# A change to a kernel

A Trainium2 kernel in raw Bass. Each change is traced through the code before it is run; then its result is given, and at the end why.

## The inputs

From the reference program:

~~~python
D_MODEL = 1024
BATCH = 1
SEQ = 1024
DEPTH = 2
GRID_W = 64
CTX_LEN = 256
ROPE_THETA = 10000.0
Q_BLOCK = 128
EPS = 1e-6
HALF_WIDTH = D_MODEL // 2
A_HEAD_DIM = 64
A_HEADS = HALF_WIDTH // A_HEAD_DIM
A_KV_HEADS = 2
A_WIDTH = A_HEADS * A_HEAD_DIM
A_KV_WIDTH = A_KV_HEADS * A_HEAD_DIM
B_HEAD_DIM = 128
B_HEADS = HALF_WIDTH // B_HEAD_DIM
B_WIDTH = B_HEADS * B_HEAD_DIM
B_CONV = 3
B_CHUNK = 128
IN_EVEN = A_WIDTH + 2 * A_KV_WIDTH + 4 * B_WIDTH + 4 * B_HEADS
MIX_EVEN = A_WIDTH + B_WIDTH
C_HEAD_DIM = 64
C_V_DIM = 2 * C_HEAD_DIM
C_HEADS = HALF_WIDTH // C_V_DIM
C_WIDTH = C_HEADS * C_V_DIM
D_HEADS = 4
D_Q_LORA = 256
D_KV_LORA = 128
D_NOPE = 64
D_ROPE = 32
D_V_DIM = HALF_WIDTH // D_HEADS
D_WIDTH = D_HEADS * D_V_DIM
IN_ODD = 3 * C_WIDTH + D_Q_LORA + D_KV_LORA + D_ROPE
MIX_ODD = C_WIDTH + D_WIDTH
N_EXPERTS = 32
N_GROUPS = 4
TOP_K = 2
D_EXPERT = 512
MOE_BLOCK = 128
kernel_name = "hybrid_gqa_mlstm_diffattn_mla_moe_prefix_dit"
~~~

The reference program's inputs, by name, type and shape:

~~~text
x: float32 [1, 1024, 1024]
c: float32 [1, 1024]
ctx: float32 [1, 256, 1024]
c_ctx: float32 [1024]
w_ada: float32 [2, 1024, 6144]
b_ada: float32 [2, 6144]
g_mix: float32 [2, 1024]
g_ffn: float32 [2, 1024]
e_w_in: float32 [1, 1024, 2832]
e_w_out: float32 [1, 1024, 1024]
e_g_q: float32 [1, 64]
e_g_k: float32 [1, 64]
e_conv_w: float32 [1, 3, 1024]
e_conv_b: float32 [1, 1024]
e_b_gates: float32 [1, 16]
e_g_h: float32 [1, 512]
o_w_in: float32 [1, 1024, 1952]
o_w_out: float32 [1, 1024, 1024]
o_g_qc: float32 [1, 64]
o_g_kc: float32 [1, 64]
o_lam: float32 [1, 4, 64]
o_g_sub: float32 [1, 128]
o_g_cq: float32 [1, 256]
o_w_uq: float32 [1, 256, 384]
o_g_ckv: float32 [1, 128]
o_w_ukv: float32 [1, 128, 768]
o_g_qd: float32 [1, 96]
o_g_kd: float32 [1, 96]
w_router: float32 [1024, 32]
b_router: float32 [32]
w1: float32 [2, 32, 1024, 512]
w3: float32 [2, 32, 1024, 512]
w2: float32 [2, 32, 512, 1024]
~~~

## The kernel

This version passes the check below. Parts that the changes do not touch are left out, as marked.

~~~python
# ... lines 1 to 3 stand in the diff
from concourse import mybir
F32 = mybir.dt.float32
I32 = mybir.dt.int32
U32 = mybir.dt.uint32
F32R = mybir.dt.float32r
ALU = mybir.AluOpType
ACT = mybir.ActivationFunctionType
AX = mybir.AxisListType
P = 128
D = 1024
KD = D // P
SEQ, CTX = 1024, 256
T = SEQ + CTX
# ... lines 17 to 22 left out
BH, BD = 4, 128
# ... lines 24 to 27 left out
DK = DN + DR
CW = CH * CV
IN_ODD = 3 * CW + DQL + DKL + DR
# ... lines 31 to 37 stand in the diff
        self.sem, self.base, self.k = nc.alloc_semaphore(name), 0, 0
    def up(self, k=1):
        self.k += k
        return self.sem, k
    def now(self):
        return self.sem, self.base + self.k
    def turn(self, i, per):
        if i is None:
            return
        self.start = self.base + self.k if not hasattr(self, "start") or self.start is None else self.start
        self.base, self.k, self.per = self.start + i * per, 0, per
    def turned(self, turns):
        assert self.k == self.per, (self.k, self.per)
        self.base, self.k, self.start = self.start + turns * self.per, 0, None
# ... lines 52 to 56 left out
    for _ in range(3):
# ... lines 58 to 72 left out
def modulation(nc, g, A, L):
    NB = 4
    NCH = 2 * 6 * D // 512
    RING, LOW_RING = 4, 2
    with nc.cleanup_on_exit():
        last = nc.alloc_sbuf_tensor("wa_last", [P, KD * 512], F32)
# ... lines 79 to 83 left out
        th = nc.alloc_sbuf_tensor("th", [P, 2 * KD], F32)
        cs = nc.alloc_sbuf_tensor("cs", [P, 2, KD], F32)
        cs4 = nc.alloc_sbuf_tensor("cs4", [P, 4, KD], F32R)
        hi = nc.alloc_sbuf_tensor("wa_hi", [P, RING, 512], F32R)
        lo = nc.alloc_sbuf_tensor("wa_lo", [P, LOW_RING, 512], F32R)
        both = nc.alloc_sbuf_tensor("mod_both", [P, 2, 4, 2], F32)
# ... lines 90 to 96 left out
        w_in = [nc.alloc_semaphore(f"w_in{b}") for b in range(NB)]
# ... lines 98 to 100 left out
        used, hi_ready, lo_ready = (nc.alloc_semaphore("mod_" + n) for n in ("used", "hi_ready", "lo_ready"))
# ... lines 102 to 130 left out
            def _(pool):
                pool.dma_start(g.x_dram[0:CTX, :], A["ctx"].rearrange("b t d -> (b t) d")).then_inc(x_copied, 16)
                pool.dma_start(g.x_dram[CTX:T, :], A["x"].rearrange("b t d -> (b t) d")).then_inc(x_copied, 16)
                pool.wait_ge(x_copied, 32)
# ... lines 135 to 244 left out
    for first, second, op, at in ((cos, sin, ALU.subtract, 0), (sin, cos, ALU.add, 1)):
# ... lines 246 to 251 left out
def walk_tiles(eng, tile, c=None, per=0):
# ... lines 253 to 265 left out
    first = isinstance(i, int) and i == 0 and h == 0
    return first, final, final and h == 1, (i, 0) if h else (i - 1, 1), (i + 1, 0) if h else (i, 1)
def modulation_of(g, layer, i, h, k):
    kind = 1 if isinstance(i, int) and i == 0 else 0
# ... lines 270 to 277 left out
        hT = nc.alloc_sbuf_tensor("hT", [P, 2, KD, P], F32)
        S = Shared()
        qk = nc.alloc_sbuf_tensor("qk", [P, QK], F32)
        S.sq = nc.alloc_sbuf_tensor("sq", [P, QK], F32)
        S.nrm = nc.alloc_sbuf_tensor("nrm", [P, QK], F32)
        qkr = S.sq
        S.ra = nc.alloc_sbuf_tensor("ra", [P, AH + AKV, AD // 2], F32)
        S.rb = nc.alloc_sbuf_tensor("rb", [P, AH + AKV, AD // 2], F32)
        vo = nc.alloc_sbuf_tensor("vo", [P, 2 * BW], F32)
        S.ss = nc.alloc_sbuf_tensor("hn_ss", [P, 16], F32)
        S.r = nc.alloc_sbuf_tensor("hn_r", [P, 16], F32)
        S.s1 = nc.alloc_sbuf_tensor("hn_s1", [P, 16], F32)
        S.s2 = nc.alloc_sbuf_tensor("hn_s2", [P, 16], F32)
# ... lines 291 to 294 left out
        def s(name):
            return nc.alloc_semaphore("ep_" + name)
        x_sq, xh_ready = s("x_sq"), s("xh_ready")
        x_in = [s("x_in0"), s("x_in1")]
        t_done, h_act, h_dve = s("t_done"), s("h_act"), s("h_dve")
# ... lines 300 to 307 left out
            def _(sp):
                for h in range(2):
                    sp.dma_start(x[:, h, :], g.x_dram[h * P:(h + 1) * P, :]).then_inc(x_in[h], 16)
                with sp.Fori(0, PAIRS - 1) as j:
                    for h in range(2):
                        sp.wait_ge(t_done, j * 4 + 2 * h + 2)
                        sp.dma_start(x[:, h, :], g.x_dram[bass.ds(j * 256 + (2 + h) * P, P), :]).then_inc(x_in[h], 16)
            @block.gpsimd
            def _(pool):
                pool.memset(zeros[:, :], 0.0).then_inc(zeroed, 1)
                pool.wait_ge(zeroed, 1)
                rows = g.y_dram.rearrange("(b p) d -> p b d", p=P)
                for half in range(2):
                    pool.dma_start(rows[:, :, half * 512:(half + 1) * 512],
                                   zeros[:, :].unsqueeze(1).to_broadcast([P, MAXB, 512])).then_inc(filled, 16)
                pool.wait_ge(filled, 32)
# ... lines 324 to 499 left out
    def s(name):
        return nc.alloc_semaphore("ml_" + name)
# ... lines 502 to 674 left out
                def own():
                    dve.wait_ge(*c.now())
# ... lines 677 to 809 left out
    def s(name):
        return nc.alloc_semaphore(tag + name)
# ... lines 812 to 816 left out
        ps_t = nc.alloc_psum_tensor(tag + "ps_t", [P, 512], F32)
# ... lines 818 to 820 left out
        mixed, t_done, t_out, o_done, o_out = s("mixed"), s("t_done"), s("t_out"), s("o_done"), s("o_out")
        def walk(eng, visit, start=None, own=None, per_job=0):
# ... lines 823 to 940 left out
                def own():
                    dve.wait_ge(*c.now())
# ... lines 943 to 994 left out
        self.turns, self.ntiles, self.scale, self.jobs, self.stage = turns, ntiles, scale, jobs, stage
# ... lines 996 to 1014 left out
        mm = pe.matmul(ps[:, k * P:(k + 1) * P], col[:, k:k + 1].to_broadcast([P, P]), g.ident, start=True, stop=True)
# ... lines 1016 to 1019 left out
    def s(name):
        return nc.alloc_semaphore(tag + name)
# ... lines 1022 to 1024 left out
    for _, kind in tiles:
        if kind not in kinds:
# ... lines 1027 to 1031 left out
        rows = nc.alloc_sbuf_tensor(tag + "rows", [P, NROW, D], F32)
# ... lines 1033 to 1047 left out
        w_in = [s(f"w_in{n}") for n in range(4)]
# ... lines 1049 to 1085 left out
                def own():
                    pool.wait_ge(*pc.now())
# ... lines 1088 to 1203 left out
                def own():
                    dve.wait_ge(*c.now())
# ... lines 1206 to 1250 left out
    M.heads, M.rows = BH, L.hb[:, :, :]
# ... lines 1252 to 1261 left out
    def s(name):
        return nc.alloc_semaphore("op_" + name)
# ... lines 1264 to 1266 left out
        hT = nc.alloc_sbuf_tensor("op_hT", [P, 2, KD, P], F32)
        qk = nc.alloc_sbuf_tensor("op_qk", [P, QK], F32)
        S = Shared()
        S.sq, S.nrm, gains = L.spare[:, 0:QK], L.spare[:, QK:2 * QK], L.spare[:, 2 * QK:3 * QK]
        gqk = gains.rearrange("p (n d) -> p n d", d=CD)
        qkr = S.sq
        S.ra = nc.alloc_sbuf_tensor("op_ra", [P, NH, CD // 2], F32)
        S.rb = nc.alloc_sbuf_tensor("op_rb", [P, NH, CD // 2], F32)
        S.ss = nc.alloc_sbuf_tensor("op_ss", [P, 16], F32)
        S.r = nc.alloc_sbuf_tensor("op_r", [P, 16], F32)
        S.s1 = nc.alloc_sbuf_tensor("op_s1", [P, 16], F32)
        S.s2 = nc.alloc_sbuf_tensor("op_s2", [P, 16], F32)
# ... lines 1279 to 1281 left out
        w_in, x_sq, xh_ready, g_in = s("w_in"), s("x_sq"), s("xh_ready"), s("g_in")
        x_in = [s("x_in0"), s("x_in1")]
        t_done, h_act, h_dve = s("t_done"), s("h_act"), s("h_dve")
# ... lines 1285 to 1289 left out
            def _(sp):
                for k in range(KD):
                    sp.dma_start(w[:, k, :], A["o_w_in"][0, k * P:(k + 1) * P, :]).then_inc(w_in, 16)
                for name, (at, width) in GO.items():
                    src = A[name].rearrange("a b d -> a (b d)") if name == "o_lam" else A[name]
                    sp.dma_start(L.go[:, at:at + width], src.partition_broadcast(P)).then_inc(g_in, 16)
                for h in range(2):
                    sp.dma_start(x[:, h, :], g.x_dram[h * P:(h + 1) * P, :]).then_inc(x_in[h], 16)
                with sp.Fori(0, PAIRS - 1) as j:
                    for h in range(2):
                        sp.wait_ge(t_done, j * 4 + 2 * h + 2)
                        sp.dma_start(x[:, h, :], g.x_dram[bass.ds(j * 256 + (2 + h) * P, P), :]).then_inc(x_in[h], 16)
# ... lines 1302 to 1445 left out
    def s(name):
        return nc.alloc_semaphore("ol_" + name)
# ... lines 1448 to 1455 left out
        S = Shared()
        S.sq, S.nrm = L.spare[:, 0:2 * NH * DK], L.spare[:, 2 * NH * DK:4 * NH * DK]
        S.ra = nc.alloc_sbuf_tensor("ol_ra", [P, NH, DR // 2], F32)
        S.rb = nc.alloc_sbuf_tensor("ol_rb", [P, NH, DR // 2], F32)
        S.ss, S.r, S.s1, S.s2 = (nc.alloc_sbuf_tensor("ol_" + n, [P, 2 * NT], F32) for n in ("ss", "r", "s1", "s2"))
        e12 = nc.alloc_sbuf_tensor("ol_e12", [P, 2], F32)
        ps_t = nc.alloc_psum_tensor("ol_ps_t", [P, 512], F32)
        ps_u = nc.alloc_psum_tensor("ol_ps_u", [P, 3, 512], F32)
        ps_x = nc.alloc_psum_tensor("ol_ps_x", [P, 2, 2, 512], F32)
        c = Count(nc, "ol_dve_step")
        w_in, lam_sum, lam_exp = s("w_in"), s("lam_sum"), s("lam_exp")
        zs_ready, t_done, t_out, u_done, u_act, u_dve = s("zs_ready"), s("t_done"), s("t_out"), s("u_done"), s("u_act"), s("u_dve")
        qk_ready, x_done, x_act, x_dve = s("qk_ready"), s("x_done"), s("x_act"), s("x_dve")
        def walk(eng, turn, c=None, per=0):
            with eng.Fori(0, PAIRS - 1) as i:
                if c:
                    c.turn(i, per)
                turn(i, False)
            if c:
                c.turned(PAIRS - 1)
            turn(PAIRS - 1, True)
        with nc.Block() as block:
            @block.sync
            def _(sp):
                sp.dma_start(wuq[:, :, :], A["o_w_uq"][0].rearrange("(k p) n -> p k n", p=P)).then_inc(w_in, 16)
                sp.dma_start(wukv[:, :], A["o_w_ukv"][0]).then_inc(w_in, 16)
# ... lines 1482 to 1546 left out
                def own():
                    dve.wait_ge(*c.now())
# ... lines 1549 to 1631 left out
def odd_mix(g, A, L):
    M = Shared()
# ... lines 1634 to 1636 left out
    M.heads, M.rows = CH, L.cat[:, :, 0:CW]
# ... lines 1638 to 1642 left out
def route(nc, g, A, layer, R, nt):
    tag = f"rt{layer}_"
    n, m = nt * NE, nt * NG
    def s(name):
        return nc.alloc_semaphore(tag + name)
    with nc.cleanup_on_exit():
        def sb(name, cols, dt=F32):
# ... lines 1650 to 1664 stand in the diff
        consts, tok_ready, assigned, counted, placed, cleared, scattered, listed = (
            s("consts"), s("tok_ready"), s("assigned"), s("counted"), s("placed"), s("cleared"), s("scattered"), s("listed"))
        def ge(ap):
            return ap[:, 0:n].rearrange("p (a e) -> p a e", e=PER)
        def te(ap):
            return ap[:, 0:n].rearrange("p (t e) -> p t e", e=NE)
        with nc.Block() as block:
            @block.gpsimd
# ... lines 1673 to 1679 stand in the diff
                pool.wait_ge(tok_ready, 1)
                pool.wait_ge(cleared, 16)
                pool.wait_ge(placed, 1)
                for k in range(2 * nt):
                    pool.indirect_dma_start(out=R.list_dram, out_offset=bass.IndirectOffsetOnAxis(slot_i[:, k:k + 1].bitcast(U32), 0),
# ... lines 1685 to 1697 stand in the diff
                pe.matmul(ps_a[:, 0:n], g.consts[:, 2 * P:3 * P], tmp[:, 0:n], start=True, stop=True)
                pe.matmul(ps_b[:, 0:n], g.ones, tmp[:, 0:n], start=True, stop=True).then_inc(counted, 1)
            @block.vector
            def _(dve):
                def own():
# ... lines 1703 to 1709 stand in the diff
                    dve.tensor_reduce(top2, src3, AX.X, ALU.max).then_inc(*c.up())
                    own()
                    dve.tensor_tensor(one3, src3, top2.unsqueeze(2).to_broadcast(wide), ALU.is_equal).then_inc(*c.up())
                    own()
                    key3 = key[:, 0:groups * count].rearrange("p (a e) -> p a e", e=count)
                    dve.tensor_tensor(key3, one3, down[:, PER - count:PER].unsqueeze(1).to_broadcast(wide), ALU.mult).then_inc(*c.up())
                    own()
                    dve.tensor_reduce(best[:, 0:groups], key3, AX.X, ALU.max).then_inc(*c.up())
                    own()
                    dve.tensor_tensor(one3, key3, best[:, 0:groups].unsqueeze(2).to_broadcast(wide), ALU.is_equal).then_inc(*c.up())
# ... lines 1720 to 1741 left out
                for k in range(2):
                    dve.tensor_tensor(R.gate[:, 0:nt, k], gs[:, k * nt:(k + 1) * nt], gs[:, 3 * nt:4 * nt], ALU.mult).then_inc(*c.up())
                dve.wait_ge(counted, 1)
                dve.tensor_tensor(key[:, 0:n], ps_a[:, 0:n], tmp[:, 0:n], ALU.subtract).then_inc(*c.up())
                dve.memset(sel[:, 0:NE], 0.0).then_inc(*c.up())
                for t in range(1, nt):
                    own()
                    dve.tensor_tensor(sel[:, t * NE:(t + 1) * NE], sel[:, (t - 1) * NE:t * NE], ps_b[:, (t - 1) * NE:t * NE], ALU.add).then_inc(*c.up())
# ... lines 1750 to 1777 stand in the diff
                    own()
                    dve.tensor_tensor(te(one), te(one), te(key), ALU.mult).then_inc(*c.up())
# ... lines 1780 to 1786 stand in the diff
                own()
# ... lines 1788 to 1942 stand in the diff
        return nc.alloc_semaphore(tag + name)
    with nc.cleanup_on_exit():
        kinds = sorted({sec[2] for sec in M.sections})
        rows = nc.alloc_sbuf_tensor(tag + "rows", [P, len(kinds), D], F32)
        x = nc.alloc_sbuf_tensor(tag + "x", [P, 4, D], F32)
        y = nc.alloc_sbuf_tensor(tag + "y", [P, 4, 2, D], F32)
        ps = nc.alloc_psum_tensor(tag + "ps", [P, 2, D], F32)
# ... lines 1950 to 1952 left out
        pairs = []
        for count, tile0, kind in M.sections:
            pairs += [(tile0 + 2 * j, kind) for j in range(count)]
        with nc.Block() as block:
            @block.sync
            def _(sp):
                for n, (tile, kind) in enumerate(pairs):
                    for h in range(2):
                        b, use = 2 * (n % 2) + h, n // 2
                        if use:
                            sp.wait_ge(x_st[b], 16 * use)
                        sp.dma_start(x[:, b, :], M.x_rows(tile + h)).then_inc(x_in[b], 16)
            @block.gpsimd
            def _(pool):
                for n, (tile, kind) in enumerate(pairs):
                    for h in range(2):
                        b = 2 * (n % 2) + h
                        if n > 1:
                            pool.wait_ge(x_new, 2 * (n - 2) + h + 1)
                        for k in range(2):
                            pool.indirect_dma_start(out=y[:, b, k, :], out_offset=None, in_=R.y_dram,
                                                    in_offset=bass.IndirectOffsetOnAxis(R.dest[:, 2 * (tile + h) + k:2 * (tile + h) + k + 1].bitcast(U32), 0)).then_inc(y_in[b], 16)
            @block.tensor
            def _(pe):
                for n, kind in enumerate(kinds):
                    broadcast_rows(pe, g, ps[:, n, :], g.mod[:, layer * 48 + V_G2 * KD:layer * 48 + V_G2 * KD + KD, kind], row_mm)
            @block.scalar
            def _(act):
                for n, (tile, kind) in enumerate(pairs):
                    for h in range(2):
                        b = 2 * (n % 2) + h
                        act.wait_ge(x_new, 2 * n + h + 1)
                        act.dma_start(R.final(tile + h), x[:, b, :]).then_inc(x_st[b], 16)
                for b in range(4):
                    act.wait_ge(x_st[b], 16 * len(pairs[b // 2::2]))
            @block.vector
            def _(dve):
                def own():
                    dve.wait_ge(*c.now())
# ... lines 1992 to 1995 left out
                for n, (tile, kind) in enumerate(pairs):
                    for h in range(2):
                        b, use = 2 * (n % 2) + h, n // 2
                        y0, y1 = y[:, b, 0, :], y[:, b, 1, :]
                        dve.wait_ge(y_in[b], 32 * (use + 1))
# ... lines 2001 to 2004 left out
                        dve.tensor_tensor(y0, y0, rows[:, kinds.index(kind), :], ALU.mult).then_inc(*c.up())
                        own()
                        dve.wait_ge(x_in[b], 16 * (use + 1))
# ... lines 2008 to 2027 stand in the diff
    g.x_dram = nc.dram_tensor("x_stream", (T, D), F32, kind="Internal").ap()
    g.consts = nc.alloc_sbuf_tensor("consts_sb", [P, NCONST], F32)
    g.ident = g.consts[:, 0:P]
    g.ones = g.consts[:, P:2 * P]
    g.cols = nc.alloc_sbuf_tensor("cols", [P, COLS_B], F32)
    g.mod = nc.alloc_sbuf_tensor("mod", [P, 96, 2], F32)
    g.gain = nc.alloc_sbuf_tensor("gain", [P, 2, 2, KD, 2], F32)
    g.rope = nc.alloc_sbuf_tensor("rope_sb", [P, NT, 96], F32)
    g.gbc = nc.alloc_sbuf_tensor("gbc", [P, GB_N], F32)
    g.broadcasts = [(n, g.gbc[:, GB[n][0]:GB[n][0] + GB[n][1]]) for n in GB]
    g.bc = {n: g.gbc[:, GB[n][0]:GB[n][0] + GB[n][1]] for n in GB}
# ... lines 2039 to 2045 stand in the diff
    with nc.cleanup_on_exit():
        L = Shared()
        L.qT = nc.alloc_sbuf_tensor("qT", [P, 4, T], F32)
        L.kT = nc.alloc_sbuf_tensor("kT", [P, T], F32)
        L.v = nc.alloc_sbuf_tensor("v", [P, NT, AKW], F32)
        L.gates = nc.alloc_sbuf_tensor("gates", [P, NT, 4 * BH], F32)
        L.zT = nc.alloc_sbuf_tensor("zT", [P, 8, T], F32)
        with nc.cleanup_on_exit():
            L.w = nc.alloc_sbuf_tensor("w", [P, KD, IN_EVEN], F32)
            L.w_in = nc.alloc_semaphore("e_w_in_loaded")
# ... lines 2056 to 2060 left out
        if only is None or 2 in only:
# ... lines 2062 to 2068 left out
        M = even_mix(g, A, L)
# ... lines 2070 to 2073 left out
    if upto in (5, 6, 7):
        return
    with nc.cleanup_on_exit():
# ... lines 2077 to 2102 left out
        M = odd_mix(g, A, L)
# ... lines 2104 to 2106 left out
    R.final = lambda t: out[0, t * P:(t + 1) * P, :]
    ffn(nc, g, A, 1, M, R, NTL, upto)
def places(vectors):
    at, out = 0, {}
# ... lines 2111 to 2122 left out
    consts = np.concatenate([np.eye(P, dtype=np.float32), np.ones((P, P), np.float32), upper, lower,
                             (upper - 1) * np.float32(BIG), (lower - 1) * np.float32(BIG)], axis=1)
# ... lines 2125 to 2133 left out
    return consts, np.concatenate(rope, axis=1).astype(np.float32)
# ... lines 2135 to 2141 left out
    consts, rope = constants()
# ... lines 2143 to 2152 left out
~~~

## The check

Each version is built for the chip and then run in the instruction-level simulator with its race detector on. The run must end, and the outputs must be finite and agree with the reference within bounds. A version can fail by a data race, a semaphore race, a deadlock, NaN or inf, wrong values, a read of memory that it has not written, or a refusal by the build. The simulator fills memory that was never written with NaN and refuses most reads of bytes that still belong to an earlier tile. The race detector takes semaphore waits and drains, with what follows from them, as order. Queue order serves between TensorE's matmuls and transposes, except in the row-tile case below; on another engine it does not order a compute instruction's write after an earlier compute instruction's read, whatever the distance. It also counts as data races, when nothing orders them, two engines on one PSUM bank and 32-partition quadrant, reads included; two matmuls from different row tiles of one tiling mode into one bank and quadrant; and two Pool instructions in which different Q7 cores both read or both write the same 16 partitions, the cores being counted from each operand's start partition. A wait on an engine's compute instruction covers its earlier compute instructions. Most reads of SBUF or PSUM bytes last written under another tensor's name are refused, padding included.

## Change 1, to the kernel above

~~~diff
--- before.py
+++ after.py
@@ -1,3 +1,4 @@
+import math
 from contextlib import ExitStack
 import numpy as np
 import concourse.bass as bass
@@ -31,7 +32,12 @@
 LAM_INIT = 0.8 - 0.6 * float(np.exp(-0.3))
 NE, NG, DE = 32, 4, 512
 PER = NE // NG
-MAXB = 2 * T // P + NE - 1
+HALF = P // 2
+NPAIR = NE // 2
+MAXB = 2 * T // HALF + NPAIR - 1
+LISTW = MAXB + 1
+RING = 16
+PER_PAIR = 12
 BIG = 1e30
 class Count:
     def __init__(self, nc, name):
@@ -1650,15 +1656,18 @@
             return nc.alloc_sbuf_tensor(tag + name, [P, cols], dt)
         sel, one1, one2, key, tmp = (sb(x, n) for x in ("sel", "one1", "one2", "key", "tmp"))
         m1, m2, top, best = (sb(x, m) for x in ("m1", "m2", "top", "best"))
-        down, number = sb("down", PER), sb("number", NE)
+        down = sb("down", PER)
         gs = sb("gs", 4 * nt)
         blocks, ends, ones_e = sb("blocks", NE), sb("ends", NE), sb("ones_e", NE)
         blk_i = sb("blk_i", NE, I32)
+        rounds, first, index = sb("rounds", NPAIR), sb("first", NPAIR), sb("index", NPAIR)
+        half = sb("half", NE)
         place, place_i, lo, hi = sb("place", 2 * nt), sb("place_i", 2 * nt, I32), sb("lo", 2 * nt, I32), sb("hi", 2 * nt, I32)
         lo_f, hi_f = sb("lo_f", 2 * nt), sb("hi_f", 2 * nt)
         slot_i = sb("slot_i", 2 * nt, I32)
+        rank_f, sixty_f = sb("rank_f", 2 * nt), sb("sixty_f", 2 * nt)
         tok = sb("tok", nt, I32)
-        zero = sb("zero", MAXB, I32)
+        zero = sb("zero", LISTW, I32)
         ps_a = nc.alloc_psum_tensor(tag + "ps_a", [P, 512], F32)
         ps_b = nc.alloc_psum_tensor(tag + "ps_b", [P, 512], F32)
         c = Count(nc, tag + "dve_step")
@@ -1673,7 +1682,9 @@
             def _(pool):
                 pool.iota(down[:, :], pattern=[[-1, PER]], base=PER, channel_multiplier=0,
                           allow_small_or_imprecise_dtypes=True).then_inc(consts, 1)
-                pool.iota(number[:, :], pattern=[[1, NE]], base=0, channel_multiplier=0,
+                pool.iota(index[:, :], pattern=[[1, NPAIR]], base=0, channel_multiplier=0,
+                          allow_small_or_imprecise_dtypes=True).then_inc(consts, 1)
+                pool.iota(half[:, :].rearrange("p (n h) -> p n h", h=2), pattern=[[0, NPAIR], [HALF, 2]], base=0, channel_multiplier=0,
                           allow_small_or_imprecise_dtypes=True).then_inc(consts, 1)
                 pool.memset(zero[:, :], 0).then_inc(consts, 1)
                 pool.iota(tok[:, :], pattern=[[P, nt]], base=0, channel_multiplier=1).then_inc(tok_ready, 1)
@@ -1685,13 +1696,15 @@
                                             in_=tok[:, k // 2:k // 2 + 1], in_offset=None).then_inc(scattered, 16)
             @block.sync
             def _(sp):
-                sp.wait_ge(consts, 3)
+                sp.wait_ge(consts, 4)
                 sp.dma_start(R.list_dram.rearrange("(p b) o -> p (b o)", p=P), zero[:, :]).then_inc(cleared, 16)
-                load_expert(sp, A, layer, R, 0, 0)
-                sp.wait_ge(scattered, 16 * 2 * nt)
-                sp.dma_start(R.list[:, :], R.list_dram.rearrange("(p b) o -> p (b o)", p=P)).then_inc(listed, 16)
-                load_expert(sp, A, layer, R, 1, 1)
-                sp.wait_ge(listed, 16)
+                for q in range(RING):
+                    load_chunk(sp, A, layer, R, 2 * (q // PER_PAIR), q // PER_PAIR, q % PER_PAIR)
+            @block.scalar
+            def _(act):
+                act.wait_ge(scattered, 16 * 2 * nt)
+                act.dma_start(R.list[:, :], R.list_dram.rearrange("(p b) o -> p (b o)", p=P)).then_inc(listed, 16)
+                act.wait_ge(listed, 16)
             @block.tensor
             def _(pe):
                 pe.wait_ge(assigned, 1)
@@ -1703,7 +1716,7 @@
                     dve.wait_ge(*c.now())
                 dve.memset(ones_e[:, :], 1.0).then_inc(*c.up())
                 dve.tensor_tensor(te(sel), R.scores[:, 0:nt, :], g.bc["b_router"].unsqueeze(1).to_broadcast([P, nt, NE]), ALU.add).then_inc(*c.up())
-                dve.wait_ge(consts, 3)
+                dve.wait_ge(consts, 4)
                 def first_of(src3, top2, one3, count, groups):
                     wide = [P, groups, count]
                     own()
@@ -1750,28 +1763,31 @@
                 own()
                 dve.tensor_tensor(blocks[:, :], sel[:, n - NE:n], ps_b[:, n - NE:n], ALU.add).then_inc(*c.up())
                 own()
-                dve.tensor_scalar(blk_i[:, :], blocks[:, :], float(P - 1), None, ALU.add).then_inc(*c.up())
-                own()
-                dve.tensor_scalar(blk_i[:, :], blk_i[:, :], 7, None, ALU.logical_shift_right).then_inc(*c.up())
-                own()
-                dve.tensor_scalar(blocks[:, :], blk_i[:, :], 1.0, None, ALU.max).then_inc(*c.up())
-                own()
-                dve.tensor_tensor_scan(ends[:, :], ones_e[:, :], blocks[:, :], 0.0, ALU.mult, ALU.add).then_inc(*c.up())
-                own()
-                dve.tensor_tensor(ends[:, :], ends[:, :], blocks[:, :], ALU.subtract).then_inc(*c.up())
-                own()
-                dve.tensor_tensor(number[:, :], ends[:, :], number[:, :], ALU.subtract).then_inc(*c.up())
-                own()
-                dve.scalar_tensor_tensor(out=number[:, :], in0=number[:, :], scalar=16.0, in1=blocks[:, :], op0=ALU.mult, op1=ALU.add).then_inc(*c.up())
-                own()
-                dve.tensor_scalar(number[:, :], number[:, :], -1.0, None, ALU.add).then_inc(*c.up())
-                own()
-                pairs = number[:, :].rearrange("p (n h) -> p n h", h=2)
-                dve.scalar_tensor_tensor(out=R.table[:, :].unsqueeze(2), in0=pairs[:, :, 1:2], scalar=512.0, in1=pairs[:, :, 0:1],
-                                         op0=ALU.mult, op1=ALU.add).then_inc(*c.up())
+                dve.tensor_scalar(blk_i[:, :], blocks[:, :], float(HALF - 1), None, ALU.add).then_inc(*c.up())
+                own()
+                dve.tensor_scalar(blk_i[:, :], blk_i[:, :], 6, None, ALU.logical_shift_right).then_inc(*c.up())
+                own()
+                dve.tensor_copy(blocks[:, :], blk_i[:, :]).then_inc(*c.up())
+                own()
+                dve.tensor_reduce(rounds[:, :], blocks[:, :].rearrange("p (n h) -> p n h", h=2), AX.X, ALU.max).then_inc(*c.up())
+                own()
+                dve.tensor_scalar(rounds[:, :], rounds[:, :], 1.0, None, ALU.max).then_inc(*c.up())
+                own()
+                dve.tensor_tensor_scan(ends[:, 0:NPAIR], ones_e[:, 0:NPAIR], rounds[:, :], 0.0, ALU.mult, ALU.add).then_inc(*c.up())
+                own()
+                dve.tensor_tensor(first[:, :], ends[:, 0:NPAIR], rounds[:, :], ALU.subtract).then_inc(*c.up())
+                own()
+                dve.tensor_tensor(index[:, :], first[:, :], index[:, :], ALU.subtract).then_inc(*c.up())
+                own()
+                dve.scalar_tensor_tensor(out=index[:, :], in0=index[:, :], scalar=32.0, in1=rounds[:, :], op0=ALU.mult, op1=ALU.add).then_inc(*c.up())
+                own()
+                dve.tensor_scalar(R.table[:, 0:NPAIR], index[:, :], -1.0, None, ALU.add).then_inc(*c.up())
+                dve.tensor_copy(R.table[:, NPAIR:NPAIR + 1], ends[:, NPAIR - 1:NPAIR]).then_inc(*c.up())
                 dve.tensor_tensor(key[:, 0:n], key[:, 0:n], sel[:, 0:n], ALU.add).then_inc(*c.up())
-                own()
-                dve.scalar_tensor_tensor(out=te(key), in0=ends[:, :].unsqueeze(1).to_broadcast([P, nt, NE]), scalar=float(P), in1=te(key),
+                dve.scalar_tensor_tensor(out=blocks[:, :].rearrange("p (n h) -> p n h", h=2), in0=first[:, :].unsqueeze(2).to_broadcast([P, NPAIR, 2]),
+                                         scalar=float(P), in1=half[:, :].rearrange("p (n h) -> p n h", h=2), op0=ALU.mult, op1=ALU.add).then_inc(*c.up())
+                own()
+                dve.scalar_tensor_tensor(out=te(key), in0=blocks[:, :].unsqueeze(1).to_broadcast([P, nt, NE]), scalar=2048.0, in1=te(key),
                                          op0=ALU.mult, op1=ALU.add).then_inc(*c.up())
                 pl = place[:, :].rearrange("p (t k) -> p t k", k=2)
                 for k, one in enumerate((one1, one2)):
@@ -1780,7 +1796,19 @@
                     own()
                     dve.tensor_reduce(pl[:, :, k], te(one), AX.X, ALU.add).then_inc(*c.up())
                 own()
-                dve.tensor_copy(R.dest[:, 0:2 * nt], place[:, :]).then_inc(*c.up())
+                dve.tensor_copy(place_i[:, :], place[:, :]).then_inc(*c.up())
+                own()
+                dve.tensor_scalar(lo[:, :], place_i[:, :], 2047, None, ALU.bitwise_and).then_inc(*c.up())
+                dve.tensor_scalar(hi[:, :], place_i[:, :], 11, None, ALU.logical_shift_right).then_inc(*c.up())
+                own()
+                dve.tensor_copy(rank_f[:, :], lo[:, :]).then_inc(*c.up())
+                dve.tensor_scalar(lo[:, :], lo[:, :], 6, None, ALU.logical_shift_right).then_inc(*c.up())
+                dve.tensor_copy(hi_f[:, :], hi[:, :]).then_inc(*c.up())
+                own()
+                dve.tensor_copy(sixty_f[:, :], lo[:, :]).then_inc(*c.up())
+                dve.tensor_tensor(rank_f[:, :], rank_f[:, :], hi_f[:, :], ALU.add).then_inc(*c.up())
+                own()
+                dve.scalar_tensor_tensor(out=R.dest[:, 0:2 * nt], in0=sixty_f[:, :], scalar=float(HALF), in1=rank_f[:, :], op0=ALU.mult, op1=ALU.add).then_inc(*c.up())
                 own()
                 dve.tensor_scalar(lo[:, :], R.dest[:, 0:2 * nt], P - 1, None, ALU.bitwise_and).then_inc(*c.up())
                 dve.tensor_scalar(hi[:, :], R.dest[:, 0:2 * nt], 7, None, ALU.logical_shift_right).then_inc(*c.up())
@@ -1788,155 +1816,196 @@
                 dve.tensor_copy(lo_f[:, :], lo[:, :]).then_inc(*c.up())
                 dve.tensor_copy(hi_f[:, :], hi[:, :]).then_inc(*c.up())
                 own()
-                dve.scalar_tensor_tensor(out=slot_i[:, :], in0=lo_f[:, :], scalar=float(MAXB), in1=hi_f[:, :], op0=ALU.mult, op1=ALU.add).then_inc(*c.up())
+                dve.scalar_tensor_tensor(out=slot_i[:, :], in0=lo_f[:, :], scalar=float(LISTW), in1=hi_f[:, :], op0=ALU.mult, op1=ALU.add).then_inc(*c.up())
                 own()
                 dve.sem_inc(placed, 1)
-def load_expert(sp, A, layer, R, e, h):
-    for dst, name in ((R.w1, "w1"), (R.w3, "w3")):
-        sp.dma_start(dst[:, h, :, :], A[name][layer, bass.ds(e, 1), :, :].rearrange("o (k p) n -> p (o k) n", p=P)).then_inc(R.w13_in[h], 16)
-    sp.dma_start(R.w2[:, h, :, :], A["w2"][layer, bass.ds(e, 1), :, :].rearrange("o (k p) n -> p (o k) n", p=P)).then_inc(R.w2_in[h], 16)
-def split_entry(nc, entry, h):
-    one = entry // 512 if h else entry % 512
-    return nc.s_assert_within(one // 16, 0, MAXB - NE, skip_runtime_bounds_check_because="MAXB blocks at most, one each for NE experts"), one % 16
+def load_chunk(sp, A, layer, R, e, u, c):
+    slot = (u * PER_PAIR + c) % RING
+    for h in range(2):
+        if c < 8:
+            f, name, kh = c // 4, ("w1", "w3")[c // 2 % 2], c % 2
+            src = A[name][layer, bass.ds(e + h, 1), kh * 512:(kh + 1) * 512, f * 256:(f + 1) * 256].rearrange("o (k p) n -> p (o k) n", p=P)
+            dst = R.w[:, slot, h, :].rearrange("p (k n) -> p k n", n=256)
+        else:
+            src = A["w2"][layer, bass.ds(e + h, 1), (c - 8) * P:(c - 7) * P, :].rearrange("o p n -> p (o n)")
+            dst = R.w[:, slot, h, :]
+        sp.dma_start(dst, src).then_inc(R.w_in[slot], 16)
 def experts(nc, g, A, layer, R):
     tag = f"ex{layer}_"
-    KE = DE // P
+    TURN = RING // math.gcd(RING, PER_PAIR)
+    USES = TURN * PER_PAIR // RING
     def s(name):
         return nc.alloc_semaphore(tag + name)
     with nc.cleanup_on_exit():
-        w1, w3, w2, w13_in, w2_in = R.w1, R.w3, R.w2, R.w13_in, R.w2_in
-        idx = nc.alloc_sbuf_tensor(tag + "idx", [P, 3], I32)
-        xg = nc.alloc_sbuf_tensor(tag + "xg", [P, 3, D], F32)
-        xT = nc.alloc_sbuf_tensor(tag + "xT", [P, 3, KD, P], F32)
-        th = nc.alloc_sbuf_tensor(tag + "th", [P, 2, P], F32)
-        hT = nc.alloc_sbuf_tensor(tag + "hT", [P, 3, KE, P], F32)
-        y = nc.alloc_sbuf_tensor(tag + "y", [P, 3, D], F32)
-        ps_x = nc.alloc_psum_tensor(tag + "ps_x", [P, 2, 512], F32)
-        ps_h = nc.alloc_psum_tensor(tag + "ps_h", [P, 4, 512], F32)
+        idx = nc.alloc_sbuf_tensor(tag + "idx", [P, 1], I32)
+        xg = nc.alloc_sbuf_tensor(tag + "xg", [P, D], F32)
+        xT = nc.alloc_sbuf_tensor(tag + "xT", [P, KD, P], F32)
+        th = nc.alloc_sbuf_tensor(tag + "th", [P, 2, 256], F32)
+        hr = nc.alloc_sbuf_tensor(tag + "hr", [P, 2, 256], F32)
+        hT = nc.alloc_sbuf_tensor(tag + "hT", [P, 4, P], F32)
+        y = nc.alloc_sbuf_tensor(tag + "y", [P, D], F32)
+        ps_h = nc.alloc_psum_tensor(tag + "ps_h", [P, 2, 2, 512], F32)
+        ps_x = nc.alloc_psum_tensor(tag + "ps_x", [P, 512], F32)
+        ps_t = nc.alloc_psum_tensor(tag + "ps_t", [P, 512], F32)
         ps_y = nc.alloc_psum_tensor(tag + "ps_y", [P, 2, 512], F32)
-        w_used, written = s("w_used"), s("written")
-        idx_done, idx_seen, gathered = s("idx_done"), s("idx_seen"), [s("gathered0"), s("gathered1"), s("gathered2")]
-        t_done, x_act, x_dve, h_done, th_done, th_used, h_ready = (s("t_done"), s("x_act"), s("x_dve"), s("h_done"),
-                                                                  s("th_done"), s("th_used"), s("h_ready"))
-        y_done, y_act, y_dve, y_st = s("y_done"), s("y_act"), s("y_dve"), [s("y_st0"), s("y_st1"), s("y_st2")]
-        def walk(eng, block_of, expert_end=None):
-            with eng.Fori(0, NE // 2) as i:
-                entry = eng.value_load(R.table[0:1, bass.ds(i, 1)], min_val=0, max_val=512 * 512 - 1)
-                for h in range(2):
-                    e = i * 2 + h
-                    before, more = split_entry(nc, entry, h)
-                    first = before + e
-                    block_of(i, e, h, h, first, 2, i)
-                    with eng.If(more > 0):
-                        with eng.Fori(0, more) as b:
-                            gb = nc.s_assert_within(first + b + 1, 1, MAXB - 1, skip_runtime_bounds_check_because="the experts have MAXB blocks at most")
-                            block_of(i, e, h, 2, gb, 1, before + b)
-                    if expert_end:
-                        expert_end(i, e, h)
+        w_used = s("w_used")
+        idx_done, gathered, x_turned, x_act, x_dve = s("idx_done"), s("gathered"), s("x_turned"), s("x_act"), s("x_dve")
+        gate_done, up_done, th_done, th_used, h_ready, h_turned, hT_ready = (
+            s("gate_done"), s("up_done"), s("th_done"), s("th_used"), s("h_ready"), s("h_turned"), s("hT_ready"))
+        y_done, y_act, y_dve, y_st = s("y_done"), s("y_act"), s("y_dve"), s("y_st")
+        def total_rounds(eng):
+            return eng.value_load(R.table[0:1, NPAIR:NPAIR + 1], min_val=NPAIR, max_val=MAXB)
         with nc.Block() as block:
             @block.sync
             def _(sp):
-                with sp.Fori(1, NE // 2) as i:
-                    for h in range(2):
-                        sp.wait_ge(w_used, i * 2 + h + 1)
-                        load_expert(sp, A, layer, R, i * 2 + h, h)
+                def pair(i, u):
+                    for c in range(PER_PAIR):
+                        q = u * PER_PAIR + c
+                        if isinstance(i, int) and i == 0 and q < RING:
+                            continue
+                        sp.wait_ge(w_used, i * (TURN * PER_PAIR) + (q + 1 - RING))
+                        load_chunk(sp, A, layer, R, (i * TURN + u) * 2, u, c)
+                for u in range(TURN):
+                    pair(0, u)
+                with sp.Fori(1, NPAIR // TURN) as i:
+                    for u in range(TURN):
+                        pair(i, u)
             @block.gpsimd
             def _(pool):
-                def block_of(i, e, h, b3, gb, lag, use):
-                    pool.wait_ge(t_done, gb * 2 + (2 if lag == 2 else 4))
-                    pool.tensor_copy(idx[:, b3:b3 + 1], R.list[:, bass.ds(gb, 1)]).then_inc(idx_done, 1)
+                def gather(gb):
+                    pool.tensor_copy(idx[:, 0:1], R.list[:, bass.ds(gb, 1)]).then_inc(idx_done, 1)
                     pool.wait_ge(idx_done, gb + 1)
-                    pool.sem_inc(idx_seen, 1)
-                    pool.indirect_dma_start(out=xg[:, b3, :], out_offset=None, in_=R.f_dram,
-                                            in_offset=bass.IndirectOffsetOnAxis(idx[:, b3:b3 + 1].bitcast(U32), 0)).then_inc(gathered[b3], 16)
-                walk(pool, block_of)
+                    pool.indirect_dma_start(out=xg[:, :], out_offset=None, in_=R.f_dram,
+                                            in_offset=bass.IndirectOffsetOnAxis(idx[:, 0:1].bitcast(U32), 0)).then_inc(gathered, 16)
+                gather(0)
+                total = total_rounds(pool)
+                with pool.Fori(0, total) as gb:
+                    pool.wait_ge(x_turned, gb * 2 + 2)
+                    gather(nc.s_assert_within(gb + 1, 1, MAXB, skip_runtime_bounds_check_because="a round more than there are, which nothing reads"))
+                pool.wait_ge(gathered, total * 16 + 16)
             @block.tensor
             def _(pe):
-                pe.sem_inc(t_done, 4)
-                pe.sem_inc(w_used, 2)
-                def block_of(i, e, h, b3, gb, lag, use):
-                    pe.wait_ge(gathered[b3], use * 16 + 16)
+                pe.sem_inc(x_dve, 1)
+                pe.sem_inc(y_act, 1)
+                pe.sem_inc(y_dve, 1)
+                def turn_x(gb, half):
+                    if half == 0:
+                        pe.wait_ge(gathered, gb * 16 + 16)
+                        pe.wait_ge(x_dve, gb + 1)
+                    else:
+                        pe.wait_ge(x_act, gb + 1)
+                    for k in range(4):
+                        mm = pe.transpose(ps_x[:, k * P:(k + 1) * P], xg[:, (4 * half + k) * P:(4 * half + k + 1) * P], g.ident)
+                    mm.then_inc(x_turned, 1)
+                def turn_h(gb, f):
+                    pe.wait_ge(h_ready, gb * 2 + f + 1)
+                    for k in range(2):
+                        mm = pe.transpose(ps_t[:, (2 * f + k) * P:(2 * f + k + 1) * P], hr[:, f, k * P:(k + 1) * P], g.ident)
+                    mm.then_inc(h_turned, 1)
+                def round_of(i, u, gb, last):
+                    def take(c):
+                        q = u * PER_PAIR + c
+                        pe.wait_ge(R.w_in[q % RING], i * (USES * 32) + (q // RING + 1) * 32)
+                    def used(mm):
+                        if last:
+                            mm.then_inc(w_used, 1)
                     pe.wait_ge(x_act, gb + 1)
-                    pe.wait_ge(x_dve, gb + 1)
-                    for half in range(2):
-                        for k in range(4 * half, 4 * half + 4):
-                            mm = pe.transpose(ps_x[:, half, (k % 4) * P:(k % 4) * P + P], xg[:, b3, k * P:(k + 1) * P], g.ident)
-                        mm.then_inc(t_done, 1)
-                    if b3 < 2:
-                        pe.wait_ge(w13_in[h], i * 32 + 32)
-                    pe.wait_ge(x_act, gb + 2)
-                    for f in range(KE):
-                        pe.wait_ge(h_ready, gb * 4 + f + 1)
-                        for n, w in enumerate((w1, w3)):
-                            for k in range(KD):
-                                if f == 0 and n == 0 and k == 4:
-                                    pe.wait_ge(x_dve, gb + 2)
-                                mm = pe.matmul(ps_h[:, f, n * P:(n + 1) * P], w[:, h, k, f * P:(f + 1) * P], xT[:, b3, k, :],
-                                               start=k == 0, stop=k == KD - 1)
-                        mm.then_inc(h_done, 1)
-                    if b3 < 2:
-                        pe.wait_ge(w2_in[h], i * 16 + 16)
+                    for f in range(2):
+                        for w in range(2):
+                            for kh in range(2):
+                                c = f * 4 + w * 2 + kh
+                                take(c)
+                                for k4 in range(4):
+                                    k = 4 * kh + k4
+                                    if f == 0 and w == 0 and k == 4:
+                                        pe.wait_ge(x_dve, gb + 2)
+                                    for h in range(2):
+                                        rows = slice(h * HALF, (h + 1) * HALF)
+                                        mm = pe.matmul(ps_h[rows, f, w, 0:256], xT[:, k, rows], R.w[:, (u * PER_PAIR + c) % RING, h, k4 * 256:(k4 + 1) * 256],
+                                                       start=k == 0, stop=k == KD - 1)
+                                        if k4 == 0 and h == 0 and c:
+                                            used(mm)
+                            mm.then_inc((gate_done, up_done)[w], 1)
+                            if f == 1 and w == 0:
+                                turn_h(gb, 0)
+                    turn_x(gb + 1, 0)
                     pe.wait_ge(y_act, gb + 1)
                     pe.wait_ge(y_dve, gb + 1)
-                    for half in range(2):
-                        for k in range(KE):
-                            if half == 0:
-                                pe.wait_ge(h_ready, gb * 4 + 5 + k)
-                            mm = pe.matmul(ps_y[:, half, :], hT[:, b3, k, :], w2[:, h, k, half * 512:(half + 1) * 512],
-                                           start=k == 0, stop=k == KE - 1)
-                        mm.then_inc(y_done, 1)
-                def expert_end(i, e, h):
-                    pe.matmul(ps_h[:, 0, 0:P], g.ident, g.ident, start=True, stop=True).then_inc(w_used, 1)
-                walk(pe, block_of, expert_end)
+                    for k in range(4):
+                        take(8 + k)
+                        if k == 0:
+                            pe.wait_ge(hT_ready, gb * 2 + 1)
+                        if k == 2:
+                            pe.wait_ge(hT_ready, gb * 2 + 2)
+                        for half in range(2):
+                            for h in range(2):
+                                rows = slice(h * HALF, (h + 1) * HALF)
+                                mm = pe.matmul(ps_y[rows, half, :], hT[:, k, rows], R.w[:, (u * PER_PAIR + 8 + k) % RING, h, half * 512:(half + 1) * 512],
+                                               start=k == 0, stop=k == 3)
+                                if half == 0 and h == 0:
+                                    used(mm)
+                            if k == 3:
+                                mm.then_inc(y_done, 1)
+                        if k == 0:
+                            turn_h(gb, 1)
+                        if k == 1:
+                            turn_x(gb + 1, 1)
+                    if last:
+                        pe.matmul(ps_x[0:1, 0:1], g.ident[:, 0:1], g.ident[:, 0:1], start=True, stop=True).then_inc(w_used, 1)
+                turn_x(0, 0)
+                turn_x(0, 1)
+                with pe.Fori(0, NPAIR // TURN) as i:
+                    for u in range(TURN):
+                        entry = pe.value_load(R.table[0:1, bass.ds(i * TURN + u, 1)], min_val=0, max_val=32 * 64 - 1)
+                        before = nc.s_assert_within(entry // 32, 0, MAXB - NPAIR, skip_runtime_bounds_check_because="MAXB rounds at most, one each for the pairs")
+                        more = entry % 32
+                        start = before + (i * TURN + u)
+                        with pe.If(more > 0):
+                            with pe.Fori(0, more) as b:
+                                round_of(i, u, nc.s_assert_within(start + b, 0, MAXB - 1, skip_runtime_bounds_check_because="MAXB rounds at most"), False)
+                        round_of(i, u, nc.s_assert_within(start + more, 0, MAXB - 1, skip_runtime_bounds_check_because="MAXB rounds at most"), True)
             @block.scalar
             def _(act):
-                act.sem_inc(x_act, 1)
-                act.sem_inc(y_act, 1)
-                def block_of(i, e, h, b3, gb, lag, use):
-                    act.wait_ge(t_done, gb * 2 + 5)
-                    act.wait_ge(y_done, gb * 2 + (2 if lag == 2 else 4))
-                    act.copy(xT[:, b3, 0:4, :], ps_x[:, 0, :].rearrange("p (k t) -> p k t", t=P)).then_inc(x_act, 1)
-                    for f in range(KE):
-                        act.wait_ge(h_done, gb * 4 + f + 1)
-                        act.wait_ge(th_used, gb * 4 + f + 1)
-                        act.activation(th[:, f % 2, :], ps_h[:, f, 0:P], ACT.Tanh, scale=0.5).then_inc(th_done, 1)
-                    act.wait_ge(y_done, gb * 2 + 5)
-                    act.wait_ge(y_st[b3], use * 16 + 16)
-                    act.copy(y[:, b3, 0:512], ps_y[:, 0, :]).then_inc(y_act, 1)
+                act.sem_inc(th_used, 2)
+                act.sem_inc(y_st, 16)
+                def copy_x(gb):
+                    act.wait_ge(x_turned, gb * 2 + 1)
+                    act.copy(xT[:, 0:4, :], ps_x[:, :].rearrange("p (k t) -> p k t", t=P)).then_inc(x_act, 1)
+                copy_x(0)
+                total = total_rounds(act)
+                with act.Fori(0, total) as gb:
+                    for f in range(2):
+                        act.wait_ge(gate_done, gb * 2 + f + 1)
+                        act.wait_ge(th_used, gb * 2 + f + 1)
+                        act.activation(th[:, f, :], ps_h[:, f, 0, 0:256], ACT.Tanh, scale=0.5).then_inc(th_done, 1)
+                    copy_x(gb + 1)
+                    act.wait_ge(y_done, gb * 2 + 1)
+                    act.wait_ge(y_st, gb * 16 + 16)
+                    act.copy(y[:, 0:512], ps_y[:, 0, :]).then_inc(y_act, 1)
                     act.wait_ge(y_act, gb + 2)
                     act.wait_ge(y_dve, gb + 2)
-                    act.dma_start(R.y_dram[bass.ds(gb * P, P), :], y[:, b3, :]).then_inc(y_st[b3], 16)
-                for b in range(3):
-                    act.sem_inc(y_st[b], 16)
-                walk(act, block_of)
-                entry = act.value_load(R.table[0:1, NE // 2 - 1:NE // 2], min_val=0, max_val=512 * 512 - 1)
-                before, more = split_entry(nc, entry, 1)
-                for b in range(2):
-                    act.wait_ge(y_st[b], 16 + 16 * (NE // 2))
-                act.wait_ge(y_st[2], (before + more) * 16 + 16)
-                act.sem_inc(written, 1)
+                    act.dma_start(R.y_dram[bass.ds(gb * P, P), :], y[:, :]).then_inc(y_st, 16)
+                act.wait_ge(y_st, total * 16 + 16)
             @block.vector
             def _(dve):
-                dve.sem_inc(x_dve, 1)
-                dve.sem_inc(y_dve, 1)
-                dve.sem_inc(th_used, 2)
-                dve.sem_inc(h_ready, 4)
-                dve.sem_inc(y_done, 4)
-                def block_of(i, e, h, b3, gb, lag, use):
-                    dve.wait_ge(t_done, gb * 2 + 6)
-                    dve.wait_ge(y_done, gb * 2 + (2 if lag == 2 else 4))
-                    dve.tensor_copy(xT[:, b3, 4:8, :], ps_x[:, 1, :].rearrange("p (k t) -> p k t", t=P)).then_inc(x_dve, 1)
-                    for f in range(KE):
-                        dve.wait_ge(th_done, gb * 4 + f + 1)
-                        dve.scalar_tensor_tensor(out=hT[:, b3, f, :], in0=th[:, f % 2, :], scalar=1.0, in1=ps_h[:, f, 0:P],
-                                                 op0=ALU.add, op1=ALU.mult).then_inc(th_used, 1)
-                        dve.wait_ge(th_used, gb * 4 + f + 3)
-                        dve.scalar_tensor_tensor(out=hT[:, b3, f, :], in0=hT[:, b3, f, :], scalar=0.5, in1=ps_h[:, f, P:2 * P],
-                                                 op0=ALU.mult, op1=ALU.mult).then_inc(h_ready, 1)
-                    dve.wait_ge(y_done, gb * 2 + 6)
-                    dve.wait_ge(y_st[b3], use * 16 + 16)
-                    dve.tensor_copy(y[:, b3, 512:1024], ps_y[:, 1, :]).then_inc(y_dve, 1)
-                walk(dve, block_of)
+                def copy_x(gb):
+                    dve.wait_ge(x_turned, gb * 2 + 2)
+                    dve.tensor_copy(xT[:, 4:8, :], ps_x[:, :].rearrange("p (k t) -> p k t", t=P)).then_inc(x_dve, 1)
+                copy_x(0)
+                total = total_rounds(dve)
+                with dve.Fori(0, total) as gb:
+                    for f in range(2):
+                        dve.wait_ge(th_done, gb * 2 + f + 1)
+                        dve.scalar_tensor_tensor(out=hr[:, f, :], in0=th[:, f, :], scalar=1.0, in1=ps_h[:, f, 0, 0:256], op0=ALU.add, op1=ALU.mult).then_inc(th_used, 1)
+                        dve.wait_ge(th_used, gb * 2 + f + 3)
+                        dve.wait_ge(up_done, gb * 2 + f + 1)
+                        dve.scalar_tensor_tensor(out=hr[:, f, :], in0=hr[:, f, :], scalar=0.5, in1=ps_h[:, f, 1, 0:256], op0=ALU.mult, op1=ALU.mult).then_inc(h_ready, 1)
+                        dve.wait_ge(h_turned, gb * 2 + f + 1)
+                        dve.tensor_copy(hT[:, 2 * f:2 * f + 2, :], ps_t[:, f * 256:(f + 1) * 256].rearrange("p (k t) -> p k t", t=P)).then_inc(hT_ready, 1)
+                    copy_x(gb + 1)
+                    dve.wait_ge(y_done, gb * 2 + 2)
+                    dve.wait_ge(y_st, gb * 16 + 16)
+                    dve.tensor_copy(y[:, 512:1024], ps_y[:, 1, :]).then_inc(y_dve, 1)
 def combine(nc, g, A, layer, M, R):
     tag = f"cb{layer}_"
     def s(name):
@@ -2008,20 +2077,19 @@
                         dve.tensor_tensor(x[:, b, :], x[:, b, :], y0, ALU.add).then_inc(x_new, 1)
 def ffn(nc, g, A, layer, M, R, nt, upto):
     with nc.cleanup_on_exit():
-        R.list = nc.alloc_sbuf_tensor(f"list{layer}", [P, MAXB], I32)
-        R.table = nc.alloc_sbuf_tensor(f"table{layer}", [P, NE // 2], I32)
         R.dest = nc.alloc_sbuf_tensor(f"dest{layer}", [P, 2 * NT], I32)
         R.gate = nc.alloc_sbuf_tensor(f"gate{layer}", [P, NT, 2], F32)
-        R.w1 = nc.alloc_sbuf_tensor(f"w1_{layer}", [P, 2, KD, DE], F32)
-        R.w3 = nc.alloc_sbuf_tensor(f"w3_{layer}", [P, 2, KD, DE], F32)
-        R.w2 = nc.alloc_sbuf_tensor(f"w2_{layer}", [P, 2, DE // P, D], F32)
-        R.w13_in, R.w2_in = ([nc.alloc_semaphore(f"{n}_in{h}_{layer}") for h in range(2)] for n in ("w13", "w2"))
-        route(nc, g, A, layer, R, nt)
-        if upto == 5:
-            return
-        experts(nc, g, A, layer, R)
-        if upto == 6:
-            return
+        with nc.cleanup_on_exit():
+            R.list = nc.alloc_sbuf_tensor(f"list{layer}", [P, LISTW], I32)
+            R.table = nc.alloc_sbuf_tensor(f"table{layer}", [P, NPAIR + 1], I32)
+            R.w = nc.alloc_sbuf_tensor(f"w_ring{layer}", [P, RING, 2, 1024], F32)
+            R.w_in = [nc.alloc_semaphore(f"w_in{q}_{layer}") for q in range(RING)]
+            route(nc, g, A, layer, R, nt)
+            if upto == 5:
+                return
+            experts(nc, g, A, layer, R)
+            if upto == 6:
+                return
         combine(nc, g, A, layer, M, R)
 def build(nc, A, out, upto=99, only=None):
     g = Shared()
@@ -2039,7 +2107,7 @@
     g.vo_dram = nc.dram_tensor("vo_dram", (T, 2 * BW), F32, kind="Internal").ap()
     R = Shared()
     R.f_dram = nc.dram_tensor("f_dram", (T, D), F32, kind="Internal").ap()
-    R.list_dram = nc.dram_tensor("list_dram", (P * MAXB, 1), I32, kind="Internal").ap()
+    R.list_dram = nc.dram_tensor("list_dram", (P * LISTW, 1), I32, kind="Internal").ap()
     g.y_dram = R.y_dram = nc.dram_tensor("y_dram", (P * MAXB, D), F32, kind="Internal").ap()
     R.final = lambda t: g.x_dram[t * P:(t + 1) * P, :]
     R.scores = nc.alloc_sbuf_tensor("scores", [P, NT, NE], F32)
~~~

### Trace

**Step 1. The diff in order.**
- Header: `MAXB` becomes 2*1280//64+16-1 = 55; `LISTW` 56, `RING` 16, `PER_PAIR` 12.
- `route`, tensors: `number` goes; `rounds`, `first`, `index`, `half`, `rank_f`, `sixty_f` come; `zero` widens.
- `route`, queues: `consts` reaches 4, SP preloads 16 ring chunks, and the list load moves to ACT.
- `route`, DVE: places are computed for 64-row halves; the table becomes one entry per pair plus a total.
- `load_chunk` replaces `load_expert`, with ring `R.w` and semaphores `R.w_in[slot]`.
- `experts`: rewritten. Buffers are single; PSUM is `ps_h` 4 banks, `ps_x` 1, `ps_t` 1, `ps_y` 2; all five engine programs are new.
- `ffn`: the list, table and ring move to an inner scope. `build`: `list_dram` grows.

**Step 2. Space.** PSUM is 4+1+1+2 = 8 banks, as many as the removed 2+4+2. In SBUF the ring is 16*2*1024*4 = 128 KiB against 96 KiB of old weights, while the expert buffers go from 43 KiB to 18 KiB. The old weights also stayed live through `combine`, whose `x` and `y` take 48 KiB plus `rows`. So the old peak was at least 96+48+4 = 148 KiB and the new one is 146 KiB, and the ring is now released before `combine`. The list and table add little.

**Step 3. Route arithmetic.** The largest `first` is 54, so a base is at most 54*128+64 = 6976; times 2048 that is about 14.29 million, below 2^24, so the fp32 sum is exact. The rank is below 2048. Then `R.dest` = base + rank + 64*(rank>>6): rank 70 in the second half with `first` 0 gives 64+70+64 = 198, which is row 70 of round 1, its upper half row 6. Correct. A table entry is 32*(first-index)+rounds-1; rounds are at most 20, so `entry % 32` holds and the entry stays below 2048.

Does `blocks` get overwritten while it is read? Its last reader is the reduce into `rounds`, followed by `own()`. The reads of `index` and `half` follow `dve.wait_ge(consts, 4)`. `hi_f` and `rank_f` have an `own()` before their use. These close.

**Step 4. Ring counts.** `TURN` = 16/4 = 4 and `USES` = 3. Per pair `used` fires at c = 1..7 (7 times) and at k = 0..3 (4 times), and the closing matmul adds 1: 12 in all. The first load after the preload, q = 16, needs `w_used` >= 1, and that increment sits on chunk 1's first matmul, so chunk 0's reads are over. For i = 1, u = 0, c = 0 the wait is 48-15 = 33: chunk 32, which held slot 0, is finished then. PE waits `i*96 + (q//16+1)*32`, two DMAs of 16 per chunk, and one slot never has two uses in flight. The ring holds.

**Step 5. Matmul layout.** `ps_h[rows, f, w, 0:256]` takes 64 stationary columns and K = 128, so h = 0 and h = 1 write partitions 0-63 and 64-127, separate quadrants of one bank. The PSUM page of the Trainium skill says a first matmul clears bits only in its own quadrants, so the two groups do not disturb each other. Both use all rows, so there are no differing row tiles.

**Step 6. `th`, `hr`, `ps_h`, `ps_t`, `hT`.** For round 0, f = 0: ACT waits `gate_done` 1, writes `th`; DVE waits `th_done` 1, `up_done` 1, then raises `h_ready` to 1; PE transposes and raises `h_turned`; DVE copies to `hT`. PE issues up f0 and gate f1 before `turn_h(gb, 0)`, so nothing is waiting in a circle. `turn_h(gb, 1)` comes after `hT_ready` >= 1, so DVE has left bank `ps_t`. Round 1 rewrites `ps_h` only after PE has seen `hT_ready` >= 2, which covers DVE's reads and, through `th_done`, ACT's. `hT` is rewritten after DVE's `y_done` wait.

**Step 7. `ps_x`, transposes.** One bank now serves both halves. `turn_x(gb, 1)` waits `x_act` >= gb+1, so ACT has copied half 0. `turn_x(gb, 0)` waits `x_dve` >= gb+1; PE supplies the first 1 and DVE's copy of round gb-1 makes the next. Those pairs are ordered.

**Step 8. `ps_x`, the closing matmul.** There is one more writer of that bank: `pe.matmul(ps_x[0:1, 0:1], g.ident[:, 0:1], g.ident[:, 0:1], start=True, stop=True).then_inc(w_used, 1)`, under `if last`. Is DVE's copy of the same bank over by then?

Take pair 0 with one round, gb = 0. After k == 1, PE runs `turn_x(1, 1)` and raises `x_turned` to 4. DVE's `copy_x(1)` waits `x_turned` >= 4, then reads `ps_x[:, :]`, element [0, 0] included. PE goes on through k = 2 and k = 3 to the closing matmul. Its waits on the way are `take(10)`, `take(11)` and `hT_ready` >= 2.

`hT_ready` reaches 2 at DVE's copy for f = 1, the instruction just before `copy_x(1)` in DVE's program, so it says nothing about `copy_x(1)`. The `w_in` waits are met by SP's preload of 16 ring chunks in `route`, which waits for nothing in `experts`. The `x_dve` wait that would cover the copy, >= 3, comes in `turn_x(2, 0)` and also in round 1's k = 4 matmul, both later than the closing matmul. So nothing orders the write after the read.

The two accesses are on different engines, in one bank and quadrant 0, at overlapping bytes. The PSUM page warns that a TensorE write meeting a VectorE read there raises a collision error. If the write lands first, DVE also picks up 1.0 in place of a gathered value. The removed version put this matmul into `ps_h[:, 0, 0:P]`; here it moved to a bank with a live reader. The pattern recurs at every pair's last round.

**Step 9. Remaining places.** `xg` is regathered after `x_turned` gb*2+2, when both halves are transposed. The extra round gb+1 at the end reads list column `total` <= 55, inside `LISTW`. `xT` is rewritten only after `turn_x(gb+1, 0)`, which follows all readers of `xT`. `y` is guarded by `y_st` and `y_done`. PE's start increments of `x_dve`, `y_act` and `y_dve` precede, through `x_turned`, any other increment that a wait counts. No second fault appears here.

**Step 10. Weighing.** The route arithmetic, ring and space close. What remains is the unordered pair on `ps_x`: PE's closing matmul against DVE's `copy_x(gb + 1)`. No semaphore chain separates them on any schedule, so a detector working from waits should report it at pair 0 of the first layer's experts, before any output is compared. Wrong values would be only a possible later effect. The forecast is a data race.

Verdict before the run: it fails with a data race (chance of passing: 4 in 100).

### Result

The version failed with a data race.

~~~text
PsumBankConflict: PSUM bank conflict (core 0): DVE READ(ex0_ps_x) and the earlier PE WRITE(ex0_ps_x) both use PSUM bank 4, partitions 0-31, and nothing orders them: the earlier instruction is PE instruction #4258 and engine DVE is only synchronized with PE instructions through #4249.
Prior Instruction I-9726 :  PE Matmult out=[dt.float32@ex0_ps_x_set:[[512, 1], [1, 1]]] in=[dt.float32@consts_sb_set:[[768, 128], [1, 1]], dt.float32@consts_sb_set:[[768, 128], [1, 1]]] start_tensor_calc=True stop_tensor_calc=True tile_size=(128, 32) tile_position=(0, 0)  update:S[ex0_w_used]++1
Current Instruction I-10748 : DVE TensorCopy wait:S[ex0_x_turned]>=R[DVE_tmp_10745] out=[dt.float32@ex0_xT_set+512:[[1024, 128], [1, 512]]] in=[dt.float32@ex0_ps_x_set:[[512, 128], [1, 512]]]  update:S[ex0_x_dve]++1
~~~

## Trying a fix

Step 8 found this fault. PE #4258 is its closing matmul into `ex0_ps_x`; the DVE reader, I-10748, is `copy_x`, synchronized with PE only through #4249. The completion marker needs a drained bank, and `ps_h` qualifies after `hT_ready`. Route has a similar unordered DVE pair on `lo`: `rank_f` copy, then in-place shift.

~~~diff
--- before.py
+++ after.py
@@ -1803,4 +1803,5 @@
                 own()
                 dve.tensor_copy(rank_f[:, :], lo[:, :]).then_inc(*c.up())
+                own()
                 dve.tensor_scalar(lo[:, :], lo[:, :], 6, None, ALU.logical_shift_right).then_inc(*c.up())
                 dve.tensor_copy(hi_f[:, :], hi[:, :]).then_inc(*c.up())
@@ -1952,5 +1953,5 @@
                             turn_x(gb + 1, 1)
                     if last:
-                        pe.matmul(ps_x[0:1, 0:1], g.ident[:, 0:1], g.ident[:, 0:1], start=True, stop=True).then_inc(w_used, 1)
+                        pe.matmul(ps_h[0:1, 0, 0, 0:1], g.ident[:, 0:1], g.ident[:, 0:1], start=True, stop=True).then_inc(w_used, 1)
                 turn_x(0, 0)
                 turn_x(0, 1)
~~~

Before the marker PE waits `hT_ready` for both halves, which follows DVE's reads of `ps_h` and, through `th_done`, ACT's. The next gate group starts with `start=True`, so the marker's value is overwritten. Counts and space stay the same; the added `own()` waits only for issued DVE work. The remaining risk is a second fault in the rewritten experts or the route arithmetic, which the first failure hid; the recount of their waits finds none. Chance of passing: 86 in 100.

The patched version passed the check.

The run confirms that `ps_h` is a safe place for the marker in the simulator; the patched version was not run on a chip. The patch cures the fault and gives up no overlap between PE and DVE's `copy_x`. The added `own()` on `lo` was not tested alone, and the first run named nothing in `route`, so no run shows that it was needed. By the check's stated rule the pair is unordered without it, since DVE's queue order does not order the shift's write after the copy's read. Element [0, 0] of `ps_t` would serve too, after `hT_ready`.

## Why change 1 failed

The deciding rule is in the Trainium skill's page "PSUM — Partial Sum Buffer" and in the check alike: two engines on one bank and quadrant need order between them. Before the change the closing matmul wrote `ps_h[:, 0, 0:P]`, and PE had by then waited `h_ready` up to gb*4+8, which covered DVE's reads of that bank and, through `th_done`, ACT's.

A chip could be harmed by the failing version, since nothing keeps the two accesses apart. The page reports a collision error and wrong read data for overlapping accesses, and a write landing first puts 1.0 into `xT`.

The trace in hindsight. Step 8 decided it, and it holds: nothing that PE waits for between `turn_x(1, 1)` and the closing matmul covers DVE's copy. The gap of nine PE instructions, eight matmuls and the marker, fits that count. Step 8's case of the write landing first is the order the message shows, with the PE write as the earlier access. The patched version's pass settles for the simulator, on this run's inputs, the doubts taken up in steps 2 to 7 and 9: space, place arithmetic, ring counts, the matmuls with 64 stationary columns and the handshakes. The runs reported no second fault. The trace passed over the pair on `lo` in `route`: step 3 does not take it up, and step 10's claim that only the pair on `ps_x` remains is too narrow by the check's stated rule. Step 3's ranks rest partly on left-out lines, where `tmp` is filled; step 8 rests on printed lines alone.

To carry over. When a dummy matmul that only carries a semaphore increment is pointed at another PSUM bank, list the other engines' accesses to that bank and quadrant, and find what orders the matmul before or after each of them.
